# A change to a kernel

A Trainium2 kernel in raw Bass. Each change is traced through the code before it is run; then its result is given, and at the end why.

## The inputs

From the reference program:

~~~python
D_MODEL = 2048
BATCH = 1
SEQ = 256
DEPTH = 1
GLA_HEADS = 4
GLA_DK = D_MODEL // 2
GLA_DV = D_MODEL
GLA_HK = GLA_DK // GLA_HEADS
GLA_HV = GLA_DV // GLA_HEADS
GLA_RANK = 16
GLA_TAU = 16.0
GLA_CHUNK = 64
FOX_HEADS = 16
FOX_HD = D_MODEL // FOX_HEADS
FOX_BLOCK = 128
FOX_W = FOX_HEADS * FOX_HD
D_FF = 4 * D_MODEL
N_MOD = 6
EPS = 1e-6
IN_SIZES = (GLA_DK, GLA_DK, GLA_DV, GLA_DV, GLA_RANK,
            FOX_W, FOX_W, FOX_W, FOX_HEADS,
            D_MODEL, D_MODEL)
D_IN = 2 * GLA_DK + 2 * GLA_DV + GLA_RANK + 3 * FOX_W + FOX_HEADS + 2 * D_MODEL
kernel_name = "hybrid_gla_fox_adaln_block"
_drawn_inputs = setup_inputs
def setup_inputs(seed: int = 0) -> dict:
    key = jax.random.key(seed)
    ks = jax.random.split(key, 20)
    f32 = jnp.float32
    nrm = lambda k, shape, s: jax.random.normal(k, shape, f32) * s
    D = D_MODEL
    return {
        "x": nrm(ks[0], (BATCH, SEQ, D), 1.0),
        "c": nrm(ks[1], (BATCH, D), 1.0),
        "w_ada": nrm(ks[2], (DEPTH, D, N_MOD * D), 0.5 * D ** -0.5),
        "b_ada": nrm(ks[3], (DEPTH, N_MOD * D), 0.01),
        "g_norm1": 1.0 + nrm(ks[4], (DEPTH, D), 0.05),
        "w_in": nrm(ks[5], (DEPTH, D, D_IN), D ** -0.5),
        "w_gla_a_up": nrm(ks[6], (DEPTH, GLA_RANK, GLA_DK), GLA_RANK ** -0.5),
        "b_gla_a": 1.0 + nrm(ks[7], (DEPTH, GLA_DK), 0.5),
        "g_gla_out": 1.0 + nrm(ks[8], (DEPTH, GLA_HV), 0.05),
        "b_fox_f": 2.0 + nrm(ks[9], (DEPTH, FOX_HEADS), 1.0),
        "w_proj_gla": nrm(ks[10], (DEPTH, GLA_DV, D), GLA_DV ** -0.5),
        "w_proj_fox": nrm(ks[11], (DEPTH, FOX_W, D), FOX_W ** -0.5),
        "w_out": nrm(ks[12], (DEPTH, D, D), D ** -0.5),
        "g_norm2": 1.0 + nrm(ks[13], (DEPTH, D), 0.05),
        "w_ff1": nrm(ks[14], (DEPTH, D, D_FF), D ** -0.5),
        "w_ff2": nrm(ks[15], (DEPTH, D_FF, D), D_FF ** -0.5),
        "g_final": 1.0 + nrm(ks[16], (D,), 0.05),
    }
def setup_inputs(seed=0):
    import zlib
    import numpy as np
    out = dict(_drawn_inputs(seed))
    spreads = {}
    factors = {'b_ada': 3.465, 'g_norm1': 4.654, 'g_gla_out': 8.0, 'g_norm2': 8.0}
    for name, (base, spread) in spreads.items():
        noise = np.random.default_rng([zlib.crc32(name.encode()), seed]).standard_normal(out[name].shape)
        drawn = base * np.exp(spread * noise) if base else spread * noise
        out[name] = __import__('jax').numpy.asarray(drawn.astype(out[name].dtype))
    for name, factor in factors.items():
        out[name] = (out[name] * factor).astype(out[name].dtype)
    return out
~~~

## The kernel

This version passes the check below. Parts that the changes do not touch are left out, as marked.

~~~python
import concourse.bass as bass
from concourse import mybir
F32 = mybir.dt.float32
F32R = mybir.dt.float32r
ACT = mybir.ActivationFunctionType
ALU = mybir.AluOpType
AX_X = mybir.AxisListType.X
P = 128
D = 2048
S = 256
TT = S // P
KT = D // P
NB = 512
KU = 2
UG = KT // KU
LEAD = 3
RING = 5
WRING = 4
EPS = 1e-6
BIG = 3.4e38
HK, HV = 256, 512
CH = 64
# ... lines 23 to 25 left out
FH, FD = 16, 128
FSC = FD ** -0.5
GSC = HK ** -0.5
C_GQ, C_GK, C_GV, C_GG, C_LOW = 0, 1024, 2048, 4096, 6144
C_FQ, C_FK, C_FV, C_FL, C_GA, C_GB = 6160, 8208, 10256, 12304, 12320, 14368
HEAD = [("gg", 0), ("gv", 0), ("fq", 0)]
FOX = [("qk", 0), ("fk", 0), ("fv", 0)] + [(what, it) for it in range(1, 4) for what in ("fq", "fk", "fv")]
GLA = [(what, it) for it in range(1, 4) for what in ("qk", "gg", "gv")]
# ... lines 34 to 39 left out
G_FOX = UG * len(HEAD)
G_GLA = G_FOX + UG * len(FOX)
G_MIX = G_GLA + UG * len(GLA)
G_OUT = G_MIX + UG * len(MIX)
G_FF = G_OUT + UG * len(OUT)
NG = G_FF + UG * len(FF)
CHUNKS = (8, 8)
STARTS = [sum(CHUNKS[:_c]) for _c in range(len(CHUNKS))]
UNITS = [(name, (k0 + k) // KU) for k0, w in zip(STARTS, CHUNKS) for name in HEAD for k in range(0, w, KU)]
UNITS += [(name, u) for name in NAME[len(HEAD):] for u in range(UG)]
UNIT = {what: g for g, what in enumerate(UNITS)}
BANKS, USE = {}, {}
_used = [0] * 6
for _s, _name in enumerate(NAME):
# ... lines 54 to 56 left out
    USE[_name] = _used[BANKS[_name][0]]
FRING = 14
# ... lines 59 to 98 stand in the diff
    return g + (0 if m < GATE1 else 2)
def ride(m, g0, step, sums):
    for k in range(KT):
        RIDE_AT[g0 + step * k] = ("a", (m, k))
    return sums_at(m, sums)
# ... lines 104 to 116 stand in the diff
            if k == KT:
                at = g + 4
                while any(a in SHIFT_AT for a in (at, at + 2)):
                    at += 1
# ... lines 121 to 127 stand in the diff
_g = ride(6, _g, 2, G_FF + 6)
_g = ride(7, _g, 2, _g + 2 * KT)
def sums_before(g):
    return ADA0 + sum(a < g for a in MOD_AT), sum(a < g for a in SHIFT_AT)
NORM2_UNITS = (4, 9, 14)
LAST = ("down", 15)
G_LAST = NG - UG
# ... lines 135 to 141 left out
POS_G, POS_A, STREAM = {}, {}, []
for _x in range(NG + LEAD):
# ... lines 144 to 146 left out
    if _x - LEAD in RIDE_AT:
        POS_A[RIDE_AT[_x - LEAD]] = len(STREAM)
# ... lines 149 to 155 stand in the diff
    base = (nc.sbuf_base + 31) // 32 * 32
    offset = [base]
# ... lines 158 to 161 left out
    def at(name, shape, off, dt=F32):
        return nc.alloc_sbuf_tensor_at(name, shape, dt, offset=off)
# ... lines 164 to 171 left out
    hT = new("hT", [P, KT, 2, S], F32R)
# ... lines 173 to 181 left out
    x_in = at("x_in", [P, TT, D], r1)
    xT = at("xT", [P, KT, S], r1)
    ncrow = at("ncrow", [P, FH // 2, 3 * P], r1, F32R)
    xn = at("xn", [P, TT, D], r1 + 16384)
    rm = region(KT * S * 4)
    fq = at("fq", [P, 4, S], rm)
    fk = at("fk", [P, 4, S], rm + 4096)
# ... lines 189 to 194 left out
    gs = region(12288)
    gt = region(15360)
    gq, gk, gv, gg = ([at(n + "0", shape, r1 + 16384 + o)] + [at(n, shape, gs + o)] * 3
# ... lines 198 to 200 left out
    fqk_tok = at("fqk_tok", [P, TT, NB], gs + 8192)
# ... lines 202 to 206 left out
    qv2 = at("qv2", [P, 2, CH], gt + 9216)
    ot = at("ot", [P, TT, NB], gt + 9728)
# ... lines 209 to 215 stand in the diff
    ab = at("ab", [CH, S], gt + 7168)
    gl = at("gl", [RANK + 1, S], gt + 8192)
# ... lines 218 to 236 left out
    first = [at(f"first{i}", [P, 2 * NB], off) for i, off in enumerate(
        [rm + 4096 * i for i in range(4)] + [ro + 4096 * i for i in range(1, 8)] + [rb, rb + 4096, gs + 8192])]
    ident = new("ident", [P, P])
    ones = new("ones", [P, P])
# ... lines 241 to 249 left out
    cond = new("cond", [P, KT])
    vrow = at("vrow", [2 * KT, P], gs)
    ctmp = at("ctmp", [P, KT], gs + 512)
# ... lines 253 to 259 stand in the diff
    nst = new("nst", [P, 6, 2])
    nsq = new("nsq", [P, 4, TT])
    fst = new("fst", [P, 2, 6])
    ps = [nc.alloc_psum_tensor(f"ps{i}", [P, 512], F32) for i in range(8)]
# ... lines 264 to 274 left out
    s_xl = nc.alloc_semaphore("s_xl")
    s_gfin = nc.alloc_semaphore("s_gfin")
# ... lines 277 to 284 stand in the diff
    s_mask = nc.alloc_semaphore("s_mask")
    s_init = nc.alloc_semaphore("s_init")
# ... lines 287 to 292 left out
    s_nss = nc.alloc_semaphore("s_nss")
# ... lines 294 to 299 left out
    s_nms = nc.alloc_semaphore("s_nms")
    s_ny = nc.alloc_semaphore("s_ny")
    s_nr = nc.alloc_semaphore("s_nr")
    s_xna = nc.alloc_semaphore("s_xna")
    s_xnd = nc.alloc_semaphore("s_xnd")
    s_xt = nc.alloc_semaphore("s_xt")
    s_xte = nc.alloc_semaphore("s_xte")
    s_adp = nc.alloc_semaphore("s_adp")
    s_acol = nc.alloc_semaphore("s_acol")
    s_ap = nc.alloc_semaphore("s_ap")
    s_hh = nc.alloc_semaphore("s_hh")
    s_hl = nc.alloc_semaphore("s_hl")
    s_xg1 = nc.alloc_semaphore("s_xg1")
    s_wacc = nc.alloc_semaphore("s_wacc")
    s_wsum = nc.alloc_semaphore("s_wsum")
    s_wcol = nc.alloc_semaphore("s_wcol")
    s_wadd = nc.alloc_semaphore("s_wadd")
    s_silu = nc.alloc_semaphore("s_silu")
    s_ada = nc.alloc_semaphore("s_ada")
    s_modmm = nc.alloc_semaphore("s_modmm")
    s_mod = nc.alloc_semaphore("s_mod")
    s_hi = nc.alloc_semaphore("s_hi")
    s_lo = nc.alloc_semaphore("s_lo")
    s_pe = nc.alloc_semaphore("s_pe")
    s_bank = nc.alloc_semaphore("s_bank")
    s_bk = [nc.alloc_semaphore(f"s_bk{i}") for i in range(6)]
# ... lines 326 to 373 left out
    s_cvl = nc.alloc_semaphore("s_cvl")
# ... lines 375 to 386 left out
    def source(g):
        (what, it), u = UNITS[g]
        ks = slice(KU * u, KU * u + KU)
        cols = lambda c0: slice(c0 + it * NB, c0 + it * NB + NB)
        if what == "qk":
            return [w_in_v[:, ks, c0 + it * HK:c0 + it * HK + HK] for c0 in (C_GQ, C_GK)]
        if what in ("ob", "oa", "out"):
            return [{"ob": wpb_v, "oa": wpa_v, "out": wo_v}[what][:, ks, cols(0)]]
        if what == "up":
            return [wf1_v[:, ks, cols(0)]]
        if what == "down":
            k0 = KT * (it // 4) + KU * u
            return [wf2_v[:, k0:k0 + KU, NB * (it % 4):NB * (it % 4) + NB]]
        return [w_in_v[:, ks, cols({"fq": C_FQ, "fk": C_FK, "fv": C_FV, "gg": C_GG, "gv": C_GV,
                                    "gb": C_GB, "ga": C_GA}[what])]]
    def parts(g):
# ... lines 403 to 407 left out
    def bank(name, h):
        return BANKS[name][h]
# ... lines 410 to 414 left out
    def emptied(name):
        return USE[name]
    with nc.Block() as block:
        @block.sync
        def _(sp):
            def load_bias(ag, col):
                if ag:
                    sp.wait_ge(s_ada, pieces_done(ag - 1, 0))
                for h in range(2):
                    sp.dma_start(bi[32 * h:32 * h + 1, :], b_ada[0:1, col + h * NB:col + h * NB + NB]).then_inc(s_bi, 16)
# ... lines 425 to 437 stand in the diff
                if kind == "a" and what[1] == 0:
                    load_bias(what[0], ADA_COL[what[0]])
                if pos >= RING:
                    kind_, what_ = STREAM[pos - RING]
                    if kind_ == "g":
                        sp.wait_ge(s_lo, what_ + 1)
                    elif kind_ == "w":
                        sp.wait_ge(s_wacc, 2 * what_ + 2)
                    else:
                        sp.wait_ge(s_ada, pieces_done(*what_))
                r = raw[pos % RING]
                if kind == "a":
# ... lines 450 to 465 stand in the diff
                while loaded < LOADED[p]:
# ... lines 467 to 473 stand in the diff
                load(pos)
            for t in range(TT):
                for h, done in enumerate((s_ya, s_yo)):
                    half = slice(h * (D // 2), (h + 1) * (D // 2))
                    sp.wait_ge(done, t + 1 if h == 0 else 2 * t + 2)
                    sp.dma_start(out_v[:, t, half], xl[:, t, half]).then_inc(s_out, 16)
# ... lines 480 to 486 stand in the diff
            nc.gpsimd.memset(mhi[:], BIG)
            nc.gpsimd.memset(mlo[:], -BIG)
            nc.gpsimd.memset(tri[:], 1.0)
            nc.gpsimd.memset(tri16[:], 1.0 / TAU)
# ... lines 491 to 497 stand in the diff
            for t_ in (mhi, mlo, tri, tri16):
                nc.gpsimd.affine_select(out=t_[:], in_=t_[:], compare_op=ALU.is_ge, fill=0.0, base=0,
# ... lines 500 to 521 left out
            for a in range(2):
                own = slice(a * FH // 2, (a + 1) * FH // 2)
                for row, src in ((32 * a, nch), (32 * a + 1, ncl)):
                    nc.gpsimd.dma_start(ncrow[row:row + 1, :, 0:P], src[own, 0:P]).then_inc(s_rowcum, 16)
                    nc.gpsimd.dma_start(ncrow[row:row + 1, :, P:3 * P], src[own, :]).then_inc(s_rowcum, 16)
# ... lines 527 to 529 left out
            for t in range(TT):
                pool.wait_ge(s_nms, 3 + t)
                nc.gpsimd.tensor_tensor(nst[:, 2, t:t + 1], nst[:, 1, t:t + 1], neghalf[:, 0:1], ALU.pow
                                        ).then_inc(s_ny, 1)
        @block.scalar
        def _(act):
# ... lines 536 to 541 stand in the diff
            for t in range(TT):
                nc.scalar.activation(xn[:, t, :], x_in[:, t, :], ACT.Square,
                                     accum_out=nst[:, 0, t:t + 1]).then_inc(s_nss, 1)
            def norm1_hi(kt):
                act.wait_ge(s_acol, kt // 8 + 1)
                nc.scalar.activation(hT[:, kt, 0, :], xT[:, kt, :], ACT.Copy, scale=gcol[:, 0, kt:kt + 1]
                                     ).then_inc(s_hh, 1)
            def norm1_scale(kt):
                act.wait_ge(s_hl, kt + 1)
                nc.scalar.activation(xT[:, kt, :], xT[:, kt, :], ACT.Copy, scale=gcol[:, 0, kt:kt + 1]
                                     ).then_inc(s_xg1, 1)
# ... lines 553 to 559 stand in the diff
                if g >= NG:
                    return
                act.wait_ge(s_raw[POS_G[g] % RING], landed(POS_G[g]))
                if g >= NG - WRING:
                    act.wait_ge(s_pe, g - 2 * WRING + 1)
                elif g >= WRING and g < G_LAST:
                    act.wait_ge(s_pe, g - WRING + 1)
                nc.scalar.activation(parts(g)[0][:], raw[POS_G[g] % RING][:], ACT.Copy).then_inc(s_hi, 1)
            act.wait_ge(s_nr, 3)
            nc.scalar.activation(xn[:, 1, :], x_in[:, 1, :], ACT.Copy, scale=nst[:, 5, 1:2]).then_inc(s_xna, 1)
# ... lines 570 to 581 left out
            def stage(name, dst):
                for t in range(TT):
                    bank_done(act, name, t)
                    nc.scalar.activation(dst[:, t, :], ps[bank(name, t)][:], ACT.Copy).then_inc(s_stage, 1)
# ... lines 586 to 612 left out
            def shift_silu(g):
                if SHIFT_AT.get(g - 1) == 2:
                    act.wait_ge(s_wadd, 3)
                    nc.scalar.activation(gg[0][:], gg[0][:], ACT.Silu).then_inc(s_silu, 1)
            def gla_stage(it, u):
# ... lines 618 to 621 left out
                if u == 8:
# ... lines 623 to 629 stand in the diff
                if u == 16:
# ... lines 631 to 724 left out
            for kt in range(8):
                norm1_hi(kt)
                if kt % 4 == 3:
                    hi(1 + kt // 4)
            for g in range(3, 12):
                hi(g)
            for kt in range(8, KT):
# ... lines 732 to 760 stand in the diff
                                      ).then_inc(s_wup, 16)
                        act.dma_start(bf[32:32 + FH, :], b_fox_f[0].rearrange("(h a) -> h a", a=1)).then_inc(s_bf, 16)
                    if it == 0 and u == 8:
                        take_turned(("fq", 0), ((fq, FSC),))
                    fox_stage(it, u)
                    shift_silu(G_FOX + 24 * it + u)
# ... lines 767 to 888 left out
        def _(dve):
# ... lines 890 to 899 left out
            def norm_mean(count, s_in, out_sem, n):
                dve.wait_ge(s_in, count)
                V.tensor_scalar(nst[:, 1, :], nst[:, 0, :], 1.0 / n, EPS, ALU.mult, ALU.add).then_inc(out_sem, 1)
            def newton(s_seed, count, s_own, before, col=slice(0, TT)):
                y, t1, t2, r_ = (nst[:, n, col] for n in (2, 3, 4, 5))
                dve.wait_ge(s_seed, count)
                V.tensor_tensor(t1, y, y, ALU.mult).then_inc(s_own, 1)
                dve.wait_ge(s_own, before + 1)
                V.scalar_tensor_tensor(t2, t1, -0.5, nst[:, 1, col], ALU.mult, ALU.mult).then_inc(s_own, 1)
                dve.wait_ge(s_own, before + 2)
                V.scalar_tensor_tensor(r_, t2, 1.5, y, ALU.add, ALU.mult).then_inc(s_own, 1)
                dve.wait_ge(s_own, before + 3)
            def part_sums(r):
# ... lines 913 to 915 left out
                norm_mean(2 * r - 1, s_nsum, s_nsum, D)
            def last_sum(r, count, col=slice(0, TT)):
                dve.wait_ge(s_nss, count)
                dve.wait_ge(s_nsum, 2 * r)
                V.scalar_tensor_tensor(nst[:, 1, col], nsq[:, 3, col], 1.0 / D, nst[:, 1, col], ALU.mult, ALU.add
                                       ).then_inc(s_nms, 1)
            def ada_first(p):
# ... lines 923 to 946 stand in the diff
                V.scalar_tensor_tensor(hT[:, kt, 1, :], xT[:, kt, :], gcol[:, 0, kt:kt + 1],
                                       hT[:, kt, 0, :].bitcast(F32), ALU.mult, ALU.subtract).then_inc(s_hl, 1)
            def shift_lo(kt):
                dve.wait_ge(s_hh, KT + kt + 1)
                V.scalar_tensor_tensor(hT[:, kt, 1, :], xT[:, kt, :], modc[:, 0, kt:kt + 1],
                                       hT[:, kt, 0, :].bitcast(F32), ALU.add, ALU.subtract).then_inc(s_hl, 1)
            def lo(g):
                if g >= NG:
                    return
                dve.wait_ge(s_hi, g + 1)
                top, rest = parts(g)
                V.tensor_tensor(rest[:], raw[POS_G[g] % RING][:], top[:].bitcast(F32), ALU.subtract).then_inc(s_lo, 1)
            def norm1_chunk(c, split):
                mod_first(c)
                blk = slice(8 * c, 8 * c + 8)
                dve.wait_ge(s_mod, 2 * c + 2)
                V.scalar_tensor_tensor(gcol[:, 0, blk], modc[:, 1, blk], 1.0, gcol[:, 0, blk],
                                       ALU.add, ALU.mult).then_inc(s_acol, 1)
                dve.wait_ge(s_acol, c + 1)
                dve.wait_ge(s_xte, 8)
                for kt in range(8 * c, 8 * c + 8):
                    norm1_lo(kt)
                    if kt % 4 == 3:
# ... lines 970 to 1002 stand in the diff
                if j == UG:
# ... lines 1004 to 1009 stand in the diff
                    col = modc[:, 0, kt:kt + 1]
                    if kt == 0:
                        V.tensor_scalar(acc_, w, col, None, ALU.mult).then_inc(s_wacc, inc)
                    else:
                        dve.wait_ge(s_wacc, 2 * j + n)
                        V.scalar_tensor_tensor(acc_, w, col, acc_, ALU.mult, ALU.add).then_inc(s_wacc, inc)
            def shift_add(g):
                if g not in SHIFT_AT:
                    return
                n = SHIFT_AT[g]
# ... lines 1020 to 1031 stand in the diff
                for t in range(TT):
                    dve.wait_ge(s_bk[bank(name, t)], emptied(name))
                    i = V.tensor_tensor(dst[:, t, :], dst[:, t, :], ps[7][:], ALU.add)
                i.then_inc(s_wadd, 1)
            def ada(g):
                if g not in RIDE_AT:
                    return
                kind, what = RIDE_AT[g]
                pos = POS_A[kind, what]
# ... lines 1041 to 1045 left out
                if k == 0:
# ... lines 1047 to 1051 left out
                    for h in range(2):
                        own = acc[32 * h:32 * h + 1, h * NB:h * NB + NB]
# ... lines 1054 to 1058 left out
            def mod(g):
# ... lines 1060 to 1063 left out
                if m < GATE1:
                    c0 = (2 + m // 2) * KT + m % 2 * 8
                    flat = modc[:].rearrange("p a k -> p (a k)")
                    i = V.tensor_scalar(flat[:, c0:c0 + 8], ps[7][:, 0:8], 1.0, None, ALU.mult)
                else:
                    dst = gate1 if m < 6 else gate2
                    c0 = (m % 2 * 2 + h) * NB
                    i = V.tensor_scalar(dst[:, c0:c0 + NB], ps[7][:], 1.0, None, ALU.mult)
                i.then_inc(s_mod, 1)
            f = slice(32, 32 + FH)
# ... lines 1074 to 1076 left out
            def small_join():
                dve.wait_ge(s_smm, 1)
                V.tensor_copy(tsm[:], ps[4][0:CH, S:2 * S]).then_inc(s_smt, 1)
# ... lines 1080 to 1086 stand in the diff
                dve.wait_ge(s_fz, 1)
                V.tensor_scalar(zm[f, :], sm[f, :], 0.0, None, ALU.min).then_inc(s_fz, 1)
# ... lines 1089 to 1139 left out
            def gla_decays(h):
# ... lines 1141 to 1144 left out
                V.tensor_tensor(kd[:].rearrange("p a (c t) -> p (a c) t", t=CH),
                                b4[:, :, CH - 1:CH].broadcast_to([P, 2 * NC, CH]), b4,
# ... lines 1147 to 1152 stand in the diff
                V.tensor_tensor(ki[:], gk[h][:], ki[:], ALU.mult).then_inc(s_qd, 1)
                V.tensor_tensor(kd[:], gk[h][:], kd[:], ALU.mult).then_inc(s_qd, 1)
                dve.wait_ge(s_qd, h * 5 + 1)
                last_ = ep[:].rearrange("p a (c t) -> p a c t", t=CH)[:, :, :, CH - 1:CH]
                for a in range(2):
                    i = V.tensor_tensor(qv1[:, a, :, :], qd[:, a, 2 * CH:4 * CH].rearrange("p (c t) -> p c t", t=CH),
                                        last_[:, a, 1:3, :].broadcast_to([P, 2, CH]), ALU.mult)
# ... lines 1160 to 1202 left out
            def gla_heads(it, u):
                if it == 1:
                    gla_head(0, u - 12)
                else:
                    if it == 2:
# ... lines 1208 to 1216 stand in the diff
                    if it:
                        fox_heads(it - 1, u)
# ... lines 1219 to 1361 left out
            for t in range(TT):
                col = slice(t, t + 1)
# ... lines 1364 to 1371 left out
        def _(pe):
            T = nc.tensor
            def mod(g):
# ... lines 1375 to 1383 left out
                if m < GATE1:
                    for j in range(8):
                        i = T.matmul(ps[7][:, j:j + 1], acc[:, j * P:j * P + P], ones[:, 0:1], start=True, stop=True)
                else:
                    i = T.matmul(ps[7][:], ones[:], acc[:, h * NB:h * NB + NB], start=True, stop=True)
                i.then_inc(s_modmm, 1)
            def shift_sum(g):
# ... lines 1391 to 1407 stand in the diff
                pe.wait_ge(s_xna if t else s_xnd, 1)
                if n >= 4:
                    pe.wait_ge(s_xte, n - 3)
                for k in range(4):
                    i = T.transpose(ps[b][:, k * P:k * P + P],
                                    xn[:, t, (4 * b + k) * P:(4 * b + k + 1) * P], ident[:])
                i.then_inc(s_xt, 1)
            def x2_turn(n):
                for t in range(TT):
                    pe.wait_ge(s_x2, 2 * n + t + 1)
                    pe.wait_ge(s_xte, 8 + (2 * (n - 1) + t + 1 if n else 0))
                    for k in range(4):
                        i = T.transpose(ps[4 + t][:, k * P:k * P + P],
                                        xl[:, t, (4 * n + k) * P:(4 * n + k + 1) * P], ident[:])
# ... lines 1422 to 1444 stand in the diff
            def turn(name, src):
                for t in range(TT):
                    if name[0] == "up":
                        pe.wait_ge(s_act, TT * name[1] + t + 1)
                    else:
                        pe.wait_ge(s_stage, TT * TURN[name] + t + 1)
                    for k in range(4):
                        i = T.transpose(ps[bank(name, t)][:, k * P:k * P + P], src[:, t, k * P:k * P + P], ident[:])
                    i.then_inc(s_turn, 1)
            def token_unit(name, u, src, ready=None, rows=range(TT)):
                g = UNIT[name, u]
                top, rest = parts(g)
                pe.wait_ge(s_lo, g + 1)
                for t in rows:
                    if u == 0:
                        bank_free(name, t)
                    for k in range(KU):
                        kt = KU * u + k
                        tk = slice(t * P, t * P + P)
                        for n, (hl, w) in enumerate(((0, top), (0, rest), (1, top))):
                            if ready and n != 1:
                                ready(kt, hl)
                            i = T.matmul(ps[bank(name, t)][:], src[:, kt, hl, tk], w[:, k, :],
                                         start=(kt == 0 and n == 0), stop=(kt == KT - 1 and n == 2))
                    if u == UG - 1 and t == 0:
                        i.then_inc(s_bank, 1)
                if 1 in rows:
                    i.then_inc(s_pe, 1)
            pe.wait_ge(s_vrow, 32)
# ... lines 1474 to 1498 stand in the diff
                pe.wait_ge(s_slo, 1)
                for k in range(KT):
                    T.matmul(ps[4][0:CH, :], shi[:, k, :], hT[:, k, :, :], start=(k == 0), stop=False,
                             skip_group_check=True)
                    i = T.matmul(ps[4][0:CH, 0:S], slo[:, k, :], hT[:, k, 0, :], start=False, stop=(k == KT - 1),
                                 skip_group_check=True)
# ... lines 1505 to 1592 left out
            def gla_scores(h):
# ... lines 1594 to 1599 left out
                for cc in range(NC):
                    r0 = (cc % 2) * CH
                    for q_ in range(cc, NC):
                        c0 = q_ * CH if cc < 2 else 3 * P - 4 * CH + q_ * CH
# ... lines 1604 to 1626 left out
            def gla_head(h, u):
# ... lines 1628 to 1630 left out
                    gla_values(h)
# ... lines 1632 to 1638 stand in the diff
                        fox_heads(it - 1, u)
                    else:
# ... lines 1641 to 1646 left out
                        if u == 18:
# ... lines 1648 to 1665 stand in the diff
                if it == 1:
# ... lines 1667 to 1716 left out
            for u in range(32):
# ... lines 1718 to 1722 left out
                ready = (lambda kt, hl: pe.wait_ge(s_cvl, 2 * (kt // 4) + 2)) if u < 8 else None
# ... lines 1724 to 1732 left out
            for it in range(4):
                for u in range(64):
# ... lines 1735 to 1737 left out
                    if u < 32:
                        ready = (lambda kt, hl: pe.wait_ge(s_hl if hl else s_hh, 2 * KT + kt + 1)) if it == 0 and u < 8 else None
# ... lines 1740 to 1765 left out
~~~

## The check

Each version is built for the chip and then run in the instruction-level simulator with its race detector on. The run must end, and the outputs must be finite and agree with the reference within bounds. A version can fail by a data race, a semaphore race, a deadlock, NaN or inf, wrong values, a read of memory that it has not written, or a refusal by the build. The simulator fills memory that was never written with NaN and refuses most reads of bytes that still belong to an earlier tile.

## Change 1, to the kernel above

~~~diff
--- before.py
+++ after.py
@@ -59,40 +59,43 @@
 FIRST = 2 * len(CHUNKS)
 PIECE = [(_n, _k) for _n in range(FIRST) for _k in range(KT)]
 PIECES = len(PIECE)
-P_LAST = [max(p for p in range(PIECES) if PIECE[p][0] == n) for n in range(FIRST)]
-P_0 = [0] + [p + 1 for p in P_LAST]
-def full(p):
+P_0 = [_n * KT for _n in range(FIRST)]
+P_LAST = [_n * KT + KT - 1 for _n in range(FIRST)]
+def on_pe(p):
     n, k = PIECE[p]
-    return p > P_LAST[n] - 2 or (k % 4 != 1 if n else k in (0, 7))
+    return n == 0 or p in P_LAST or (k % 3 != 1 if n == 1 else k % 8 in (1, 4, 7))
 def pieces_pe(p):
-    return sum(not full(m) for m in range(p + 1))
-def pe_group(n):
-    own = [p for p in range(P_0[n], P_LAST[n] + 1) if not full(p)]
-    return own[0], own[-1]
-LOAD_AT = [13, 14, 15] + [17 + 7 * _i // 4 for _i in range(9)] + [32] + [33 + 2 * _i for _i in range(1, 12)] + [57, 59, 61]
-FOX_EARLY = 2
-LOADED, SPLIT, RUN = [0] * PIECES, [0] * PIECES, [0] * PIECES
-for _g, _p in enumerate(LOAD_AT):
-    for _r in range(_p, PIECES):
-        LOADED[_r] = _g + 1
-    for _r in range(max(_p + 2, KT), PIECES):
-        SPLIT[_r] = _g + 1
-    if _g < G_FOX + FOX_EARLY:
-        for _r in range(max(LOAD_AT[_g | 1] + 3, KT + 1), PIECES):
-            RUN[_r] = _g + 1
+    return sum(on_pe(m) and m not in P_LAST for m in range(p + 1))
+def pieces_dve(p):
+    return sum(not on_pe(m) for m in range(p + 1))
+DVE_PIECES = pieces_dve(PIECES - 1)
+EARLY = 8
+READY = G_FOX + EARLY
+LOAD_AT = [14, 15, 16, 17, 19, 20, 22, 23, 25, 26, 28, 29] + [31 + (142 * _i + 50) // 100 for _i in range(READY + LEAD - 12)]
+def later(p, lead):
+    return max(0, -(-((p - 31) * 228 - lead) // 327))
+RUN, SPLIT, LOADED = [0] * PIECES, [0] * PIECES, [0] * PIECES
+for _p in range(PIECES):
+    LOADED[_p] = sum(_a <= _p for _a in LOAD_AT)
+    if P_0[1] <= _p < P_0[2]:
+        RUN[_p] = min(10, 1 + 9 * (_p - P_0[1]) // 14)
+        SPLIT[_p] = (4, 5, 7, 9, 11)[(_p - P_0[1]) // 3 if _p - P_0[1] < 15 else 4]
+    elif _p >= P_0[2]:
+        RUN[_p] = max(13, 12 + later(_p, 940))
+        SPLIT[_p] = max(14, 13 + later(_p, 610))
 ADA0 = 2 * FIRST
 RIDES = 8
 ADA_COL = (3 * D, 3 * D + 2 * NB, 4 * D, 4 * D + 2 * NB, 2 * D, 2 * D + 2 * NB, 5 * D, 5 * D + 2 * NB)
 GATE1 = 4
 RIDE_AT = {}
 MOD_AT = {}
-SHIFTS = KT + UG
-SHIFT_Q = (25, 27, 30, 32, 35, 37, 40, 42)
-SHIFT_AT = {46: 0}
+SHIFTS = UG + KT + UG
+SHIFT_Q = (33, 34, 36, 37, 39, 41, 43, 44)
+SHIFT_AT = {47: 0}
 def mods_before(m):
     return ADA0 + m + max(m - GATE1, 0)
 def pieces_done(m, k):
-    return 2 * (PIECES + m * KT + k + 1)
+    return 2 * (DVE_PIECES + m * KT + k + 1)
 def sums_at(m, g):
     for h in range(1 if m < GATE1 else 2):
         MOD_AT[g + 2 * h] = (m, h)
@@ -104,13 +107,15 @@
 def ride_all():
     for j, g in enumerate(SHIFT_Q):
         RIDE_AT[g] = ("w", j)
-    g, m, k, j, n, free = 28, 0, 0, UG, 0, 0
+    g, m, k, j, n, free = G_FOX + 22, 0, 0, UG, 0, 0
     while m < 6:
-        if g >= G_FOX + 24 and j < SHIFTS and (n % 2 == 0 or g < free):
+        if g >= G_FOX + 24 and j < SHIFTS and (n % 3 < 2 or g < free):
             RIDE_AT[g] = ("w", j)
             j += 1
+            if j == UG + KT:
+                SHIFT_AT[g + 4], SHIFT_AT[g + 6] = 1, 2
             if j == SHIFTS:
-                SHIFT_AT[g + 4], SHIFT_AT[g + 6] = 1, 2
+                SHIFT_AT[g + 4] = 3
         elif g >= free:
             RIDE_AT[g] = ("a", (m, k))
             k += 1
@@ -121,7 +126,7 @@
                 free = sums_at(m, at)
                 m, k = m + 1, 0
         n += 1
-        g += 5 if g < 43 else 2 if g < G_GLA else 3 if g < G_MIX or n % 2 else 2
+        g += 2 if g < G_GLA or g >= G_MIX else 3
     assert j == SHIFTS and not set(SHIFT_AT) & set(MOD_AT)
     return free
 _g = max(ride_all(), G_OUT - 5)
@@ -149,7 +154,7 @@
         STREAM.append(RIDE_AT[_x - LEAD])
 LANDED = []
 for _pos, (_kind, _what) in enumerate(STREAM):
-    _loads = 2 if _kind == "g" and UNITS[_what][0][0] == "qk" else 1
+    _loads = 2 if (_kind == "g" and UNITS[_what][0][0] == "qk") or (_kind == "w" and _what >= UG + KT) else 1
     LANDED.append((LANDED[_pos - RING] if _pos >= RING else 0) + 16 * _loads)
 def build(nc, x, c, w_ada, b_ada, g_norm1, w_in, w_gla_a_up, b_gla_a, g_gla_out, b_fox_f,
           w_proj_gla, w_proj_fox, w_out, g_norm2, w_ff1, w_ff2, g_final, out):
@@ -209,7 +214,7 @@
     am = at("am", [P, 3, P], gt + 13824)
     wup = at("wup", [RANK + 1, 2, NB], gt)
     acch = at("acch", [P, 2, 2 * NB], gt)
-    bih = at("bih", [P, 2 * NB], gs + 4096)
+    brow = at("brow", [2 * KT, P], gs + 4096)
     tsm = at("tsm", [CH, S], gt + 4096)
     sm = at("sm", [CH, S], gt + 5120)
     zm = at("zm", [CH, S], gt + 6144)
@@ -253,7 +258,8 @@
     ctm2 = at("ctm2", [P, KT], gs + 576)
     accv = at("accv", [P, 2, NB], gs)
     accq = at("accq", [P, NB], rm + 12288)
-    wcol = at("wcol", [P, 4], gs + 6144)
+    acck = at("acck", [P, NB], gs + 4096)
+    wcol = at("wcol", [P, 2, 4], gs + 6144)
     cumc = new("cumc", [P, TT, FH])
     bf = new("bf", [CH, 1])
     neghalf = new("neghalf", [P, 2])
@@ -277,8 +283,7 @@
     s_out = nc.alloc_semaphore("s_out")
     s_small = nc.alloc_semaphore("s_small")
     s_fraw = [nc.alloc_semaphore(f"s_fraw{i}") for i in range(FRING)]
-    s_bih = nc.alloc_semaphore("s_bih")
-    s_row = nc.alloc_semaphore("s_row")
+    s_brow = nc.alloc_semaphore("s_brow")
     s_raw = [nc.alloc_semaphore(f"s_raw{i}") for i in range(RING)]
     s_ident = nc.alloc_semaphore("s_ident")
     s_ones = nc.alloc_semaphore("s_ones")
@@ -425,13 +430,13 @@
             def load_first(p):
                 n, k = PIECE[p]
                 col = n % 2 * 2 * NB + (D if n < 2 else 0)
-                if p == P_0[n]:
-                    if n:
-                        sp.wait_ge(s_ada, 2 * (P_0[n - 1] + 1))
-                    sp.dma_start(bih[0:1, :], b_ada[0:1, col:col + 2 * NB]).then_inc(s_bih, 16)
-                if p >= FRING:
-                    sp.wait_ge(s_ada, 2 * (p - FRING + 1))
-                    sp.wait_ge(s_adp, pieces_pe(p - FRING))
+                before = p - FRING
+                if before in P_LAST:
+                    sp.wait_ge(s_modmm, 2 * P_LAST.index(before) + 2)
+                elif before >= 0 and on_pe(before):
+                    sp.wait_ge(s_adp, pieces_pe(before))
+                elif before >= 0:
+                    sp.wait_ge(s_ada, 2 * pieces_dve(before))
                 sp.dma_start(first[p % FRING][:], w_ada_v[:, k, col:col + 2 * NB]).then_inc(s_fraw[p % FRING], 16)
             def load(pos):
                 kind, what = STREAM[pos]
@@ -450,16 +455,16 @@
                     m, k = what
                     sp.dma_start(r[:].rearrange("p k n -> p (k n)"), w_ada_v[:, k, ADA_COL[m]:ADA_COL[m] + 2 * NB]
                                  ).then_inc(s_raw[pos % RING], 16)
-                elif kind == "w" and what >= UG:
+                elif kind == "w" and UG <= what < UG + KT:
                     both = w_in_v[:, what - UG, C_GV:C_GV + 2 * (C_GG - C_GV)].rearrange("p (a n) -> p a n", a=2)
                     sp.dma_start(r[:], both[:, :, 0:NB]).then_inc(s_raw[pos % RING], 16)
                 else:
-                    parts = source(what if kind == "g" else UNIT[("fq", 0), what])
+                    parts = source(what if kind == "g" else UNIT[("fq", 0), what] if what < UG
+                                   else UNIT[("qk", 0), what - UG - KT])
                     n = NB // len(parts)
                     for a, src in enumerate(parts):
                         sp.dma_start(r[:, :, a * n:a * n + n], src).then_inc(s_raw[pos % RING], 16)
             sp.dma_start(x_in[:], x_v).then_inc(s_x, 16)
-            sp.wait_ge(s_init, 1)
             loaded = 0
             for p in range(PIECES):
                 load_first(p)
@@ -467,7 +472,7 @@
                     load(loaded)
                     loaded += 1
             for pos in range(loaded, len(STREAM)):
-                if pos == G_FOX + 4:
+                if pos == READY + 4:
                     sp.wait_ge(s_zero, 1)
                     sp.dma_start(small[:, :, 0:RANK], w_in_v[:, :, C_LOW:C_LOW + RANK]).then_inc(s_small, 16)
                     sp.dma_start(small[:, :, 32:32 + FH], w_in_v[:, :, C_FL:C_FL + FH]).then_inc(s_small, 16)
@@ -480,7 +485,6 @@
             sp.wait_ge(s_out, 16 * 2 * TT)
         @block.gpsimd
         def _(pool):
-            nc.gpsimd.memset(bih[:], 0.0).then_inc(s_init, 1)
             nc.gpsimd.memset(ident[:], 0.0)
             nc.gpsimd.memset(ones[:], 1.0).then_inc(s_ones, 1)
             nc.gpsimd.memset(neghalf[:], -0.5)
@@ -491,7 +495,7 @@
             nc.gpsimd.memset(fm[:], 0.0)
             nc.gpsimd.memset(am[:], 0.0)
             nc.gpsimd.memset(gl[:], 1.0).then_inc(s_init, 1)
-            pool.wait_ge(s_init, 2)
+            pool.wait_ge(s_init, 1)
             nc.gpsimd.affine_select(out=ident[:], in_=ident[:], compare_op=ALU.not_equal, fill=1.0, base=0,
                                     pattern=[[-1, P]], channel_multiplier=1).then_inc(s_ident, 1)
             nc.gpsimd.memset(small[:], 0.0).then_inc(s_zero, 1)
@@ -536,6 +540,8 @@
             act.dma_start(cond[:], c[0].rearrange("(p k) -> p k", k=KT)).then_inc(s_c, 16)
             act.dma_start(vrow[0:KT, :], g_norm1[0].rearrange("(k n) -> k n", n=P)).then_inc(s_vrow, 16)
             act.dma_start(vrow[KT:2 * KT, :], g_norm2[0].rearrange("(k n) -> k n", n=P)).then_inc(s_vrow, 16)
+            act.dma_start(brow[0:KT, :], b_ada[0, D:2 * D].rearrange("(k n) -> k n", n=P)).then_inc(s_brow, 16)
+            act.dma_start(brow[KT:2 * KT, :], b_ada[0, 0:D].rearrange("(k n) -> k n", n=P)).then_inc(s_brow, 16)
             act.wait_ge(s_c, 16)
             nc.scalar.activation(ctmp[:], cond[:], ACT.Exp, scale=-1.0).then_inc(s_ce, 1)
             act.wait_ge(s_x, 16)
@@ -553,7 +559,7 @@
             def shift_hi(kt):
                 act.wait_ge(s_mod, 6 if kt < 8 else 8)
                 act.wait_ge(s_xg1, kt + 1)
-                act.wait_ge(s_pe, UNIT[HEAD[-1], kt // KU] + 1)
+                act.wait_ge(s_pe, UNIT[("qk", 0), kt // KU] + 1)
                 nc.scalar.activation(hT[:, kt, 0, :], xT[:, kt, :], ACT.Identity, bias=modc[:, 0, kt:kt + 1]
                                      ).then_inc(s_hh, 1)
             def hi(g):
@@ -623,7 +629,7 @@
                     act.wait_ge(s_qk, FH)
                     stage(("qk", it), qk_tok)
                 if u == 11:
-                    act.wait_ge(s_wadd, 3)
+                    act.wait_ge(s_wadd, 4)
                     if it > 1:
                         act.wait_ge(s_qd, 5 * it)
                     take_turned(("qk", it), ((gq[it], GSC), (gk[it], 1.0)))
@@ -732,29 +738,30 @@
                 norm1_hi(kt)
                 if kt % 4 == 3:
                     hi(12 + kt // 4 - 2)
-            for g in range(14, 27):
+            for g in range(14, READY + LEAD):
                 hi(g)
                 if g < 22:
                     for kt in (2 * (g - 14), 2 * (g - 14) + 1):
                         norm1_scale(kt)
-                if 19 <= g < 23:
-                    for kt in (2 * (g - 19), 2 * (g - 19) + 1):
+                if G_FOX + WRING <= g < G_FOX + 2 * WRING:
+                    for kt in (2 * (g - G_FOX - WRING), 2 * (g - G_FOX - WRING) + 1):
                         shift_hi(kt)
                 if g == 20:
                     take(("gg", 0), tok(gg[0]), ACT.Copy)
                 if g == 24:
                     take(("gv", 0), tok(gv[0]), ACT.Copy)
+                if g == READY:
+                    act.wait_ge(s_adp, pieces_pe(55))
+                    stage(("fq", 0), fqk_tok)
             for kt in range(8, KT):
                 shift_hi(kt)
                 if kt == 11:
-                    hi(G_FOX + LEAD)
+                    hi(READY + LEAD)
             for it in range(4):
-                for u in range(24):
-                    if it or u:
+                for u in range(0 if it else EARLY, 24):
+                    if it or u > EARLY:
                         hi(G_FOX + 24 * it + u + LEAD)
-                    if it == 0 and u == 5:
-                        stage(("fq", 0), fqk_tok)
-                    if it == 0 and u == 0:
+                    if it == 0 and u == EARLY:
                         act.dma_start(wup[0:RANK, :, :], w_gla_a_up[0].rearrange("r (a n) -> r a n", n=NB)
                                       ).then_inc(s_wup, 16)
                         act.dma_start(wup[RANK:RANK + 1, :, :], b_gla_a[0:1].rearrange("r (a n) -> r a n", n=NB)
@@ -923,24 +930,18 @@
                 n, k = PIECE[p]
                 a, b = first[p % FRING], acch[:, n % 2, :]
                 dve.wait_ge(s_fraw[p % FRING], 16 * (p // FRING + 1))
-                if p == P_0[n]:
-                    dve.wait_ge(s_bih, n * 16 + 16)
-                    if n > 1:
-                        dve.wait_ge(s_modmm, 2 * n - 2)
-                else:
-                    dve.wait_ge(s_ada, 2 * p)
-                if p == P_LAST[n]:
-                    dve.wait_ge(s_adp, pieces_pe(p))
-                    V.tensor_tensor(b[0:1, 0:NB], ps[6][0:1, :], b[0:1, 0:NB], ALU.add).then_inc(s_row, 1)
-                    dve.wait_ge(s_row, n + 1)
-                c = slice(0 if full(p) else NB, 2 * NB)
-                V.scalar_tensor_tensor(b[:, c], a[:, c], cond[:, k:k + 1], bih[:] if k == 0 else b[:, c],
-                                       ALU.mult, ALU.add).then_inc(s_ada, 2)
+                if not any(P_0[n] <= m and not on_pe(m) for m in range(p)):
+                    if n == 3:
+                        dve.wait_ge(s_modmm, 4)
+                    V.tensor_scalar(b, a[:], cond[:, k:k + 1], None, ALU.mult).then_inc(s_ada, 2)
+                    return
+                dve.wait_ge(s_ada, 2 * pieces_dve(p - 1))
+                V.scalar_tensor_tensor(b, a[:], cond[:, k:k + 1], b, ALU.mult, ALU.add).then_inc(s_ada, 2)
             def mod_first(n):
                 dve.wait_ge(s_modmm, 2 * n + 2)
                 c0 = n % 2 * 8 + (KT if n < 2 else 0)
                 flat = modc[:].rearrange("p a k -> p (a k)")
-                V.tensor_scalar(flat[:, c0:c0 + 8], ps[7][:, n % 2 * 8:n % 2 * 8 + 8], 1.0, None, ALU.mult
+                V.tensor_scalar(flat[:, c0:c0 + 8], ps[7][:, 8 * n:8 * n + 8], 1.0, None, ALU.mult
                                 ).then_inc(s_mod, 2)
             def norm1_lo(kt):
                 dve.wait_ge(s_hh, kt + 1)
@@ -970,33 +971,35 @@
                         lo(split)
                         split += 1
                 return split
-            split = 0
-            for p in range(PIECES):
-                ada_first(p)
-                if p == 2:
-                    norm_mean(2, s_nss, s_nms, D)
-                if p == 4:
-                    newton(s_ny, 1, s_nr, 0)
-                    V.tensor_scalar(xn[:, 0, :], x_in[:, 0, :], nst[:, 5, 0:1], None, ALU.mult).then_inc(s_xnd, 1)
-                if p == P_0[1]:
+            norm_mean(2, s_nss, s_nms, D)
+            newton(s_ny, 1, s_nr, 0)
+            V.tensor_scalar(xn[:, 0, :], x_in[:, 0, :], nst[:, 5, 0:1], None, ALU.mult).then_inc(s_xnd, 1)
+            lo(0)
+            split = norm1_chunk(0, 1)
+            def split_to(split, n):
+                while split < n:
                     lo(split)
-                    split = norm1_chunk(0, split + 1)
+                    if G_FOX + WRING <= split < G_FOX + 2 * WRING:
+                        for kt in (2 * (split - G_FOX - WRING), 2 * (split - G_FOX - WRING) + 1):
+                            shift_lo(kt)
+                    split += 1
+                return split
+            for p in range(P_0[1], PIECES):
                 if p == P_0[2]:
-                    split = norm1_chunk(1, split)
-                if p == P_0[3]:
+                    split = norm1_chunk(1, split_to(split, 12))
+                if p == P_0[3] + 2:
                     mod_first(2)
                     dve.wait_ge(s_mod, 6)
-                if P_0[3] < p <= P_0[3] + 8:
-                    shift_lo(p - P_0[3] - 1)
-                while split < SPLIT[p]:
-                    lo(split)
-                    split += 1
+                if not on_pe(p):
+                    split = split_to(split, SPLIT[p])
+                    ada_first(p)
+            split = split_to(split, READY + LEAD)
             mod_first(3)
             dve.wait_ge(s_mod, 8)
             for kt in range(8, KT):
                 shift_lo(kt)
                 if kt == 11:
-                    lo(G_FOX + LEAD)
+                    lo(READY + LEAD)
             def shift_piece(j, pos):
                 r = raw[pos % RING]
                 dve.wait_ge(s_raw[pos % RING], landed(pos))
@@ -1004,6 +1007,8 @@
                     dve.wait_ge(s_bt, 4)
                 if j < UG:
                     rows = [(accq[:], r[:, k, :], KU * j + k, 1) for k in range(KU)]
+                elif j >= UG + KT:
+                    rows = [(acck[:], r[:, k, :], KU * (j - UG - KT) + k, 1) for k in range(KU)]
                 else:
                     rows = [(accv[:], r[:], j - UG, 2)]
                 for n, (acc_, w, kt, inc) in enumerate(rows):
@@ -1020,12 +1025,23 @@
                 dve.wait_ge(s_wsum, n + 1)
                 if n == 0:
                     dve.wait_ge(s_bt, 4)
-                    V.tensor_scalar(wcol[:], ps[7][:, 0:4], FSC, None, ALU.mult).then_inc(s_wcol, 1)
+                    V.tensor_scalar(wcol[:, 0, :], ps[7][:, 0:4], FSC, None, ALU.mult).then_inc(s_wcol, 1)
                     dve.wait_ge(s_wcol, 1)
                     for t in range(TT):
                         dve.wait_ge(s_bk[bank(("fq", 0), t)], emptied(("fq", 0)))
                     for j in range(4):
-                        i = V.tensor_scalar(fq[:, j, :], fq[:, j, :], wcol[:, j:j + 1], None, ALU.add)
+                        i = V.tensor_scalar(fq[:, j, :], fq[:, j, :], wcol[:, 0, j:j + 1], None, ALU.add)
+                    i.then_inc(s_wadd, 1)
+                    return
+                if n == 3:
+                    V.tensor_scalar(wcol[:, 1, 0:2], ps[7][:, 0:2], GSC, None, ALU.mult).then_inc(s_wcol, 1)
+                    V.tensor_scalar(wcol[:, 1, 2:4], ps[7][:, 2:4], 1.0, None, ALU.mult).then_inc(s_wcol, 1)
+                    dve.wait_ge(s_wcol, 3)
+                    for t in range(TT):
+                        dve.wait_ge(s_bk[bank(("qk", 0), t)], emptied(("qk", 0)))
+                    for j in range(4):
+                        t_ = (gq, gk)[j // 2][0][:, j % 2, :]
+                        i = V.tensor_scalar(t_, t_, wcol[:, 1, j:j + 1], None, ALU.add)
                     i.then_inc(s_wadd, 1)
                     return
                 name, dst = ((("gv", 0), gv[0]), (("gg", 0), gg[0]))[n - 1]
@@ -1080,7 +1096,7 @@
                 dve.wait_ge(s_smt, 1)
                 V.tensor_tensor(sm[:], ps[4][0:CH, 0:S], tsm[:], ALU.add).then_inc(s_smd, 1)
                 dve.wait_ge(s_smd, 1)
-                dve.wait_ge(s_init, 2)
+                dve.wait_ge(s_init, 1)
                 V.tensor_copy(gl[0:RANK, :], sm[0:RANK, :]).then_inc(s_gl, 1)
                 dve.wait_ge(s_bf, 16)
                 V.tensor_scalar(sm[f, :], sm[f, :], bf[f, 0:1], None, ALU.add).then_inc(s_fz, 1)
@@ -1147,6 +1163,8 @@
                                 ALU.subtract).then_inc(s_bh, 1)
             def gla_decayed(h):
                 dve.wait_ge(s_e, h * 3 + 3)
+                if h == 0:
+                    dve.wait_ge(s_wadd, 4)
                 dve.wait_ge(s_bk[bank(("qk", h), 0)], emptied(("qk", h)))
                 dve.wait_ge(s_bk[bank(("qk", h), 1)], emptied(("qk", h)))
                 V.tensor_tensor(qd[:], gq[h][:], ep[:], ALU.mult).then_inc(s_qd, 1)
@@ -1208,9 +1226,9 @@
                         gla_head(0, u + 12)
                     gla_head(it - 1, u - 3)
             for it in range(4):
-                for u in range(24):
+                for u in range(0 if it else EARLY, 24):
                     g = G_FOX + 24 * it + u
-                    if it or u:
+                    if it or u > EARLY:
                         lo(g + LEAD)
                     mod(g)
                     shift_add(g)
@@ -1391,17 +1409,18 @@
                 if g not in SHIFT_AT:
                     return
                 n = SHIFT_AT[g]
-                pe.wait_ge(s_wacc, 2 * (SHIFTS if n else UG))
+                pe.wait_ge(s_wacc, 2 * (UG, UG + KT, UG + KT, SHIFTS)[n])
                 pe.wait_ge(s_btd, 4)
                 mods, shifts = sums_before(g)
                 pe.wait_ge(s_mod, mods)
                 if shifts:
                     pe.wait_ge(s_wadd, shifts)
-                if n:
+                if n in (1, 2):
                     i = T.matmul(ps[7][:], ones[:], accv[:, n - 1, :], start=True, stop=True)
                 else:
+                    of = accq if n == 0 else acck
                     for j in range(4):
-                        i = T.matmul(ps[7][:, j:j + 1], accq[:, j * P:j * P + P], ones[:, 0:1], start=True, stop=True)
+                        i = T.matmul(ps[7][:, j:j + 1], of[:, j * P:j * P + P], ones[:, 0:1], start=True, stop=True)
                 i.then_inc(s_wsum, 1)
             def norm_turn(n):
                 t, b = n // 4, n % 4
@@ -1422,23 +1441,21 @@
                     i.then_inc(s_xt, 1)
             def ada_first(p):
                 n, k = PIECE[p]
-                if full(p):
-                    return
-                p0, p1 = pe_group(n)
                 pe.wait_ge(s_fraw[p % FRING], 16 * (p // FRING + 1))
-                if p == p0 and n:
-                    pe.wait_ge(s_row, n)
-                T.matmul(ps[6][0:1, :], cond[:, k:k + 1], first[p % FRING][:, 0:NB],
-                         start=(p == p0), stop=(p == p1)).then_inc(s_adp, 1)
+                for j in range(8):
+                    c = 8 * n + j
+                    i = T.matmul(ps[7][:, c:c + 1], first[p % FRING][:, j * P:j * P + P], cond[:, k:k + 1],
+                                 start=False, stop=(p in P_LAST), skip_group_check=True)
+                if p in P_LAST:
+                    i.then_inc(s_modmm, 2)
+                else:
+                    i.then_inc(s_adp, 1)
             def sum_first(n):
-                pe.wait_ge(s_ada, 2 * (P_LAST[n] + 1))
-                if n > 1:
-                    pe.wait_ge(s_mod, 2 * n - 2)
+                pe.wait_ge(s_ada, 2 * pieces_dve(P_LAST[n]))
                 for j in range(8):
-                    c = n % 2 * 8 + j
-                    i = T.matmul(ps[7][:, c:c + 1], acch[:, n % 2, j * P:j * P + P], ones[:, 0:1],
-                                 start=True, stop=True)
-                i.then_inc(s_modmm, 2)
+                    c = 8 * n + j
+                    T.matmul(ps[7][:, c:c + 1], acch[:, n % 2, j * P:j * P + P], ones[:, 0:1],
+                             start=False, stop=False, skip_group_check=True)
             def bank_free(name, h):
                 if USE[name] > 1:
                     pe.wait_ge(s_bk[bank(name, h)], USE[name] - 1)
@@ -1474,25 +1491,30 @@
             pe.wait_ge(s_ident, 1)
             pe.wait_ge(s_ones, 1)
             T.transpose(ps[3][:, 0:2 * KT], vrow[:], ident[0:2 * KT, 0:2 * KT]).then_inc(s_vt, 1)
+            pe.wait_ge(s_brow, 32)
+            T.matmul(ps[7][:, 0:2 * KT], brow[:], ident[0:2 * KT, 0:2 * KT], start=True, stop=False,
+                     skip_group_check=True)
             pe.wait_ge(s_cond, 1)
             def row_unit(g):
                 name, u = UNITS[g]
                 if g == 0:
                     pe.wait_ge(s_xte, 8)
-                rows = 0 if g < G_FOX else KT
-                token_unit(name, u, hT, lambda kt, hl: pe.wait_ge(s_hl if hl else s_hh, rows + kt + 1))
+                token_unit(name, u, hT, lambda kt, hl: pe.wait_ge(s_hl if hl else s_hh, kt + 1))
             run = 0
             for p in range(PIECES):
-                ada_first(p)
-                if p in P_LAST:
-                    sum_first(P_LAST.index(p))
+                if on_pe(p):
+                    while run < RUN[p]:
+                        if run == READY - 1:
+                            turn(("fq", 0), fqk_tok)
+                        row_unit(run)
+                        run += 1
+                    if p in P_LAST and pieces_dve(p) > pieces_dve(P_0[PIECE[p][0]] - 1):
+                        sum_first(PIECE[p][0])
+                    ada_first(p)
                 if p == 6:
                     pe.wait_ge(s_gcol, 1)
                 if 6 <= p < 14:
                     norm_turn(p - 6)
-                while run < RUN[p]:
-                    row_unit(run)
-                    run += 1
             def small_cols():
                 for h in range(2):
                     pe.wait_ge(s_bk[bank(("fq", 0), h)], emptied(("fq", 0)))
@@ -1632,7 +1654,7 @@
                 if u == 14:
                     gla_turn(h)
             for it in range(4):
-                for u in range(24):
+                for u in range(0 if it else EARLY, 24):
                     mod(G_FOX + 24 * it + u)
                     shift_sum(G_FOX + 24 * it + u)
                     if it:
@@ -1648,18 +1670,15 @@
                             forget_sums()
                         if u == 20:
                             decay_sums()
-                    if it == 0 and u == 7:
-                        turn(("fq", 0), fqk_tok)
                     if u == 10:
                         turn(("fq", it) if it else ("qk", 0), fqk_tok)
                     if u == 18:
                         turn(("fk", it), fqk_tok)
                     if u < 8:
+                        token_unit(("fq", it), u, hT)
+                    elif u < 16:
                         ready = (lambda kt, hl: pe.wait_ge(s_hl if hl else s_hh, KT + kt + 1)) if it == 0 else None
-                        if it or u >= FOX_EARLY:
-                            token_unit(("fq", it) if it else ("qk", 0), u, hT, ready)
-                    elif u < 16:
-                        token_unit(("fk", it), u - 8, hT)
+                        token_unit(("fk", it), u - 8, hT, ready)
                     else:
                         token_unit(("fv", it), u - 16, hT)
             def gla_heads(it, u):
~~~

### Trace

1. The diff in order.
- Piece constants: `on_pe`, `pieces_dve`, `LOAD_AT`, `RUN`, `SPLIT`, `EARLY = 8`, so `READY` = 32.
- Shift tables: `SHIFTS` = 8+16+8 = 32, `SHIFT_AT` gains entry 3. `LANDED` counts 32 for the late "w" pieces.
- Buffers: `brow` (gs+4096) replaces `bih`; `acck` (gs+4096) is new; `wcol` becomes [P,2,4]. `s_brow` replaces `s_bih` and `s_row`.
- SP: `load_first` ring waits and the `s_init` wait. Pool: one memset and its increment go; `s_init` thresholds fall from 2 to 1.
- ACT: two `brow` DMAs, a longer `hi` loop, an earlier `stage(("fq", 0), fqk_tok)`.
- DVE: `ada_first`, `mod_first`, the piece loop, `shift_piece`, `shift_add`, `gla_decayed`.
- PE: `ada_first` and `sum_first` accumulate into ps[7] columns 0 to 31; `row_unit` loop; `EARLY` loop starts; `ready` moves to fk.

2. Initial value of ps[7]. `T.matmul(ps[7][:, 0:2 * KT], brow[:], ident[...], start=True, ...)` gives brow transposed, [128,32]. Columns 0..15 hold the scale bias `b_ada[0, D:2 * D]`, and 16..31 the shift bias. Column `c = 8 * n + j` puts n=0,1 in scale and n=2,3 in shift, which agrees with `col`. The Trainium skill's PSUM page says start clears the bank's bits and the write sets those of its columns, so all later `start=False` matmuls add. `s_brow` 32 covers both DMAs. Closed.

3. DVE halves. n=0 is wholly on PE, so `pieces_dve(15)` = 0 and `sum_first(0)` is skipped. n=1 puts k=1,4,7,10,13 on DVE. Its first such piece, p=17, uses `tensor_scalar` without a prior read of acch. For n=3 that write to `acch[:, 1]` waits `s_modmm` 4, after `sum_first(1)`. `sum_first` waits `2 * pieces_dve(P_LAST[n])`, each DVE piece adding 2. Closed.

4. Ring of `first`. p=14 reuses slot 0 of p=0, on PE: `s_adp` ≥ 1. p=29 reuses p=15, a P_LAST: `s_modmm` ≥ 2. p=31 reuses p=17: `s_ada` ≥ 2. P_LAST pieces do not increment `s_adp`, and `pieces_pe` omits them. `fqk_tok` shares gs+8192 with `first[13]`, whose last piece is 55, on PE (k=7); ACT waits `pieces_pe(55)`. Closed.

5. Does the early loop deadlock? RUN by ceiling: p=49: (18·228−940)/327 → 10, so 22; 55 → 26; 57 → 28; 60 → 30; 63 → 32. SPLIT[61] = 33 needs `hi(32)`, which needs `s_pe` 29; unit 28 runs before piece 60. `load(32)` sits at p=59, earlier. `hi(34)` needs `s_pe` 31: unit 30 precedes `turn(("fq", 0), ...)` at run 31. That turn needs the stage, which waits only `pieces_pe(55)` and the fq banks. Shifts at g=28..31 need `s_mod` 6, which DVE gives at p=50, when SPLIT is only 25. No cycle.

6. Shift of qk. acck columns 0:256 belong to gq and 256:512 to gk, matching `(gq, gk)[j // 2][0][:, j % 2, :]` with GSC and 1.0. `s_wcol` reaches 1, then 3. The ride starts at g=46; 24 "w" pieces at two per three steps of 2 end by about g=118, so SHIFT 3 is at about 122. G_GLA = 24+96 = 120, and the ACT wait at u=11 for `s_wadd` 4 is at 131. Reads in `gla_decayed` wait 4. Closed.

7. ps[7] is now written by PE through all pieces, while DVE reads it at `mod_first(n)`. The skill's PSUM page says a TensorE write and a VectorE read in one bank and quadrant collide even at disjoint columns, and asks for a guard by bank. Question: is each `mod_first` ordered against the next group's writes?

8. n=0 to n=1. Piece 16 is on PE, and RUN[16] = 1 forces `row_unit(0)` first. That waits `s_hh` 1, from `norm1_hi(0)`, after `s_acol` 1, after `s_mod` 2, which `mod_first(0)` gives. Ordered.

9. n=1 to n=2. The first PE piece is 33 (k=1). RUN[33] = max(13, 12+0) = 13 runs unit 12, first of the second chunk, kt=8. That needs `s_acol` 2, after `s_mod` 4. Ordered.

10. n=2 to n=3. Piece 47 gives `s_modmm` 6. Piece 48 (k=0) is on DVE; piece 49 (k=1) is on PE. RUN[47] = 21 and RUN[49] = 22, so PE runs unit 21 and then writes ps[7] columns 24..31 for piece 49. Unit 21 is a HEAD unit: its waits are `s_lo` 22 and `s_hl`/`s_hh` at most 16, all met without `s_mod` 6. `ada_first(49)` waits only `s_fraw[7]`.

11. On DVE, p=48 runs `split_to` to SPLIT[48] = 13+10 = 23, i.e. `lo(21)` and `lo(22)` if not already done, then `ada_first(48)`; `mod_first(2)` comes at p = `P_0[3] + 2` = 50. It waits `s_modmm` 6 and reads ps[7] 16:24. Once `lo(21)` is complete, PE may go through unit 21 to piece 49 while DVE does `lo(22)`, piece 48 and the read.

12. Could the load of piece 49 give the order? Its slot waits for piece 35 (k=3, on DVE): `s_ada` of piece 35, much earlier. The raw loads placed before it reach pos 24 (LOADED[48] = 25), whose ring wait is `s_lo` 20. None follows `mod_first(2)`. Pieces 52 and 55 have no `s_mod` wait of their own; units 22..25 need shift values nowhere, but unit 23, run before piece 52, waits `s_lo` 24, and DVE reaches `lo(23)` only after `mod_first(2)`. The removed `sum_first` wrote ps[7] only after `s_ada` for the whole group, which DVE issues after the previous `mod_first`; that order has gone.

13. Data bytes are disjoint (16:24 against 24:32), so only the bank makes this a conflict. Column 16..23 values themselves are final at `s_modmm` 6. `mod_first(3)` follows piece 63 with no further piece.

14. Removed `bih` memset: `gl`'s memset remains the one visible `s_init` increment, so threshold 1 fits. `shift_hi` now waits for the qk unit that last reads hT, and fk waits the shifted counts. Closed.

15. Weighing: values, counts and queues close. The one open place is bank ps[7] at piece 49 against `mod_first(2)`: a PE write and a DVE read in the same bank and all quadrants, with nothing ordering them. The earlier two group borders are ordered through a row unit; this one is not. The forecast is a PSUM bank conflict, with the reservation that the columns are disjoint.

Verdict before the run: it fails with a data race (chance of passing: 38 in 100).

### Result

The version failed with a data race.

~~~text
PsumBankConflict: PSUM bank conflict (core 0): DVE READ(ps7) and the earlier PE WRITE(ps7) both use PSUM bank 7, partitions 0-31, and nothing orders them: the earlier instruction is PE instruction #581 and engine DVE is only synchronized with PE instructions through #566.
Prior Instruction I-8422 :  PE Matmult out=[dt.float32@ps7_set+26:[[512, 128], [1, 1]]] in=[dt.float32@cond_156_set+1:[[16, 128], [1, 1]], dt.float32@first7_139_set+256:[[1024, 128], [1, 128]]] start_tensor_calc=False stop_tensor_calc=False tile_size=(128, 128) tile_position=(0, 0) 
Current Instruction I-4813 : DVE TensorScalarPtr out=[dt.float32@modc_154_set:[[64, 128], [1, 8]]] in=[dt.float32@ps7_set+16:[[512, 128], [1, 8]], 1] op0=AluOpType.mult reverse0=False op1=AluOpType.bypass reverse1=False apply_transpose=False is_tensor_scalar_addr=False is_scalar_tensor_tensor=False is_tensor_tensor_scan=False negate_second_output=False  update:S[s_mod]+=2
~~~

## Trying a fix

Steps 10 to 12 found this: PE #581 is piece 49's matmul with j=2 (`ps7_set+26`, `first7`, `cond` at 1); the DVE read from `ps7_set+16` is `mod_first(2)`, and #566 precedes it by unit 21's 12 matmuls plus three. Piece 49 must wait for `s_mod` 6.

~~~diff
--- before.py
+++ after.py
@@ -1443,4 +1443,6 @@
                 n, k = PIECE[p]
                 pe.wait_ge(s_fraw[p % FRING], 16 * (p // FRING + 1))
+                if n:
+                    pe.wait_ge(s_mod, 2 * n)
                 for j in range(8):
                     c = 8 * n + j
~~~

Each later group now writes ps[7] only after the previous `mod_first`. The new risk is a cycle at piece 49. DVE needs `lo(22)`, piece 48 and `s_modmm` 6; `hi(22)` needs `s_pe` 19, and PE has run units 0 to 20 by piece 47, so none appears. The next `s_mod` increment follows the group's own `s_modmm`. Left-out users of ps[7], or a later fault hidden by this one, remain the reservation. Chance of passing: 80 in 100.

The patched version passed the check.

The pass confirms that ordering piece 49 after `mod_first(2)` clears the conflict, with no later fault in the check; the patched version was not run on a chip. The patch cures the fault. It gives up the overlap of piece 49 with `lo(22)`, piece 48 and the read. Its waits for groups 1 and 2 repeat orders from steps 8 and 9. "must wait" is too strong: a separate bank could also serve.

## Why change 1 failed

The deciding rule is in the message: accesses by two engines to one PSUM bank and quadrant with nothing ordering them are a bank conflict, here at disjoint columns; the Trainium skill's PSUM page says that such accesses at the same time collide, even at disjoint columns. Before the change, the pieces accumulated on DVE and in ps[6], and in that phase ps[7] was written only by `sum_first`, behind the whole group's `s_ada`. On a chip, overlapping accesses raise `PSUM_COLLISION`, and readers mostly get wrong data, so a run could be harmed (not run).

The trace in hindsight. The forecast was right. Steps 10 to 12 decided it, and they hold: neither unit 21 nor the slot wait gives an order. The result settles step 15's reservation about disjoint columns for the checker. Steps 6 and 14 rest partly on left-out lines for the `gla_stage` calls and the unseen `s_init` increments; the pass of the patched version gives no sign against them.

To carry over. When accumulation moves into a PSUM bank that another engine still reads, check at each group border that the next group's first matmul into the same bank and quadrant is ordered after the previous read, even if the columns are disjoint. A direct wait gives that order, and so does a chain through other waits, as at the first two borders here.
